# A change to a kernel

A Trainium2 kernel in Tile for eight cores. Each change is traced through the code before it is run; then its result is given, and at the end why.

## The inputs

From the reference program:

~~~python
D_MODEL = 2048
BATCH = 1
SEQ = 128
DEPTH = 1
DEC_BATCH = 1
DEC_SEQ = 256
PAST_LEN = 128
GRID_W = 64
HEAD_DIM = 128
W_A = D_MODEL // 4
W_B = D_MODEL // 4
W_C = D_MODEL // 4
W_D = D_MODEL // 4
N_HEADS_A = W_A // HEAD_DIM
N_HEADS_B = W_B // HEAD_DIM
N_GROUPS_D = 4
GROUP_D = W_D // N_GROUPS_D
POOL_WINDOWS = (2, 4, 8, 16)
CHUNK_A = 64
CHUNK_B = 128
CONV_W = 3
D_FF = 5632
EPS = 1e-6
SPLIT_SIZES = (W_A,) * 5 + (W_B,) * 2 + (W_C,) * 3 + (W_D,)
D_IN = sum(SPLIT_SIZES)
SPLIT_POINTS = [int(v) for v in np.cumsum(SPLIT_SIZES)[:-1]]
kernel_name = 'hymba_style_diffusion_hgrn2_sgu_conv_pool_step'
_first_inputs = setup_float32
_narrow_inputs = setup_float32
~~~

The reference program's inputs, by name, type and shape, before any split over the cores:

~~~text
x_prompt: bfloat16 [1, 128, 2048]
x_sample: bfloat16 [1, 256, 2048]
c: bfloat16 [1, 2048]
state_hgrn: bfloat16 [1, 1, 2, 4, 128, 128]
c_ctx: bfloat16 [2048]
w_ada: bfloat16 [1, 2048, 12288]
b_ada: bfloat16 [1, 12288]
norm_mix: bfloat16 [1, 2048]
norm_ffn: bfloat16 [1, 2048]
w_in: bfloat16 [1, 2048, 5632]
lb_logits: bfloat16 [1, 2, 512]
hgrn_norm: bfloat16 [1, 512]
sgu_norm: bfloat16 [1, 512]
w_sgu: bfloat16 [1, 4, 128, 128]
b_sgu: bfloat16 [1, 4, 128]
w_conv_c: bfloat16 [1, 3, 512]
w_pool: bfloat16 [1, 4, 128, 128]
pool_scale: bfloat16 [1, 512]
w_out: bfloat16 [1, 2048, 2048]
w_up: bfloat16 [1, 2048, 11264]
w_conv_ffn: bfloat16 [1, 3, 11264]
w_down: bfloat16 [1, 5632, 2048]
norm_final: bfloat16 [2048]
~~~

## The kernel

This version passes the check below. Parts that the changes do not touch are left out, as marked.

~~~python
import numpy as np
import ml_dtypes
import concourse.bass as bass
import concourse.tile as tile
from concourse import libnrt
from concourse import mybir
BF = mybir.dt.bfloat16
F32 = mybir.dt.float32
U8 = mybir.dt.uint8
AF = mybir.ActivationFunctionType
OP = mybir.AluOpType
AX = mybir.AxisListType
EPS = 1e-6
GROUPS = [list(range(8))]
def input_shard_spec():
    return {}
def _pos_table():
    q = 512
    freq = np.exp(-np.log(10000.0) * np.arange(q, dtype=np.float32) / q).astype(np.float32)
    r = np.arange(4, dtype=np.float32)[:, None] * freq[None]
    c = np.arange(64, dtype=np.float32)[:, None] * freq[None]
    ra = np.concatenate([np.sin(r), np.cos(r)], -1)
    ca = np.concatenate([np.sin(c), np.cos(c)], -1)
    ta = ra.T.reshape(8, 128, 4).transpose(1, 0, 2).reshape(128, 32)
    tb = ca.T.reshape(8, 128, 64).transpose(1, 0, 2).reshape(128, 512)
    return np.concatenate([ta, tb], 1).astype(ml_dtypes.bfloat16)
def _band(T, w):
    m = np.zeros((T, T), np.float32)
    for t in range(T):
        lo, hi = max(t - w // 2, 0), min(t + w // 2, T)
        m[t, lo:hi] = 1.0 / (hi - lo)
        m[t, t] -= 1.0
    return m.T
def _band_table():
    out = np.zeros((4, 128, 640), np.float32)
    for g, w in enumerate((2, 4, 8, 16)):
        out[g, :, :128] = _band(128, w)
        b = _band(256, w)
        out[g, :, 128:384] = b[:128]
        out[g, :, 384:640] = b[128:]
    return out.reshape(512, 640).astype(ml_dtypes.bfloat16)
LEVELS = (1, 2, 4, 8, 16, 32, 64)
def _mask_table():
    i = np.arange(128)
    out = np.zeros((128, 7, 128), np.uint8)
    for n, m in enumerate(LEVELS):
        same = (i[:, None] // (2 * m)) == (i[None, :] // (2 * m))
        other = (i[:, None] // m) != (i[None, :] // m)
        out[:, n, :] = (same & other)
    return out.reshape(128, 7 * 128)
def view(t, off, dims):
    a = t[:]
    return bass.AP(a.tensor, a.offset + off, [list(a.ap[0])] + [list(d) for d in dims])
def kernel(tc, ins, outs):
    nc = tc.nc
    V, S, G, T = nc.vector, nc.scalar, nc.gpsimd, nc.tensor
# ... lines 57 to 59 left out
    identd = nc.inline_tensor(np.eye(128, dtype=np.float32).astype(ml_dtypes.bfloat16), name="ident_tab")
    wq = []
    hold = []
    def wload(out, in_, eng=None):
        i = (eng or nc.sync).dma_start(out, in_)
        if hold:
            tc.add_manual_dep(i.ins, hold.pop().ins.name,
                              mybir.DependencyInfo(mybir.DependencyClass.Sync, mybir.DependencyReason.DATA),
                              reason="hold")
        if len(wq) >= 3:
            tc.add_manual_dep(i.ins, wq[-3].ins.name,
                              mybir.DependencyInfo(mybir.DependencyClass.Sync, mybir.DependencyReason.DATA),
                              reason="pace")
        wq.append(i)
        return i
    import contextlib
    es = contextlib.ExitStack()
    with es:
        pers = es.enter_context(tc.tile_pool(name="pers", bufs=1))
        psb = es.enter_context(tc.tile_pool(name="psb", bufs=5, space=bass.MemoryType.PSUM))
        pst = es.enter_context(tc.tile_pool(name="pst", bufs=3, space=bass.MemoryType.PSUM))
        def big():
            return psb.tile([128, 512], F32, name="big")
        def sml():
            return pst.tile([128, 512], F32, name="sml")
        def bigb():
            return psb.tile([128, 1024], BF, name="bigb", tag="big")
        def smlb():
            return pst.tile([128, 1024], BF, name="smlb", tag="sml")
        ET = mybir.EngineType
        man = tc.manual_schedule(engines={ET.PE, ET.DVE, ET.Activation, ET.SP, ET.Pool})
        man.__enter__()
        warm = pers.tile([128, 512], BF, name="warm")
        V.memset(warm[:], 0.0)
        epst = pers.tile([128, 1], F32, name="epst")
        V.memset(epst[:], EPS)
        scr = pers.tile([128, 2], F32, name="scr")
        V.memset(scr[:], 0.0)
        ident = pers.tile([128, 128], BF, name="ident")
        nc.sync.dma_start(ident[:], identd[:])
        vp = pers.tile([32, 128], BF, name="vp")
        vb = pers.tile([8, 256], BF, name="vb")
        vw = pers.tile([3, 2, 704], BF, name="vw")
        vwc = pers.tile([3, 2, 64], BF, name="vwc")
        vh = pers.tile([6, 128], BF, name="vh")
        def table(fn):
            S.activation(scr[:, 1:2], scr[:, 0:1], fn)
        early_cm = tc.tile_pool(name="early", bufs=1)
        early = early_cm.__enter__()
        xna = early.tile([128, 3, 2048], BF, name="xna", tag="xh")
# ... lines 110 to 115 left out
        post = early.tile([128, 544], BF, name="post")
# ... lines 117 to 123 left out
        kap = hd % 2
        oth = 1 - kap
        pair = pid // 4
        def heat(n):
            ps = big()
            for _ in range(n):
                T.matmul(ps[:], warm[:, 0:128], warm[:])
        heat(7)
        e1 = early.tile([128, 8, 8], F32, name="e1")
        cc1 = tc.collective(replica_groups=GROUPS, shared_outs=[e1[:]], sems=1)
        cc = cc1.__enter__()
        ones = pers.tile([128, 128], BF, name="ones")
        G.memset(ones[:], 1.0)
        ones32 = pers.tile([128, 128], F32, name="ones32")
        G.memset(ones32[:], 1.0)
        mhalf = pers.tile([128, 3], F32, name="mhalf")
# ... lines 140 to 144 left out
        wa1 = early.tile([128, 16, 2, 256], BF, name="wa1", tag="wa1")
# ... lines 146 to 148 left out
        win = early.tile([128, 16, 3, 256], BF, name="win")
# ... lines 150 to 163 left out
        def rsqrt3(ssq, n, name, pool, dt=F32):
            t = pool.tile([128, 3], F32, name=name + "_t")
            V.tensor_scalar(t[:], ssq, 1.0 / n, EPS, OP.mult, OP.add)
            r = pool.tile([128, 3], dt, name=name + "_r")
            G.tensor_tensor(r[:], t[:], mhalf[:], OP.pow)
            return r
        def rsqrt3a(ssq, n, name, pool, dt=F32):
            t = pool.tile([128, 3], F32, name=name + "_t")
            S.activation(t[:], ssq, AF.Sqrt, bias=epst[:], scale=1.0 / n)
            r = pool.tile([128, 3], dt, name=name + "_r")
            with nc.allow_low_precision(reason="row factor enters a bf16 matmul"):
                V.reciprocal(r[:], t[:])
            return r
        xT = early.tile([128, 16, 384], BF, name="xT", tag="xTm")
        posx = early.tile([128, 2, 8, 2, 64], BF, name="posx", tag="posx")
        for c in range(2):
            V.tensor_copy(posx[:, c], view(post, c * 2, [[4, 8], [1, 2], [0, 64]]))
        id32 = pers.tile([128, 128], F32, name="id32")
# ... lines 182 to 200 left out
        def squares(c):
            for k in range(16):
                sl = xT[:, k, c * 128:(c + 1) * 128]
                T.matmul(gram[:, c * 128:(c + 1) * 128], sl, sl, start=(k == 0), stop=(k == 15))
# ... lines 205 to 213 left out
        vpT = pers.tile([128, 48], F32, name="vpT")
        V.tensor_copy(vpT[:], vps[:, 0:48])
        vbT = vpT[:, 32:48].rearrange("p (j m) -> p m j", j=2)
        cvT = pers.tile([128, 32], BF, name="cvT")
        S.activation(cvT[:], vpT[:, 0:32], AF.Silu)
        table(AF.Sqrt)
        cvk = cvT[:].rearrange("p (v k) -> p k v", v=2)
        squares(0)
        gd = early.tile([128, 3, 128], F32, name="gd", tag="gd")
        V.tensor_tensor(gd[:], gram[:, 0:384].rearrange("p (c t) -> p c t", c=3),
                        id32[:].unsqueeze(1).to_broadcast([128, 3, 128]), OP.mult)
        ssq1 = early.tile([128, 3], F32, name="ssq1")
        V.reduce_sum(ssq1[:], gd[:], axis=AX.X)
        r1 = rsqrt3a(ssq1[:], 2048.0, "r1", early, BF)
        mp = sml()
        def gemv1(m, g):
            for k in range(g * 4, g * 4 + 4):
                for j in range(2):
                    mj = m * 2 + j
                    T.matmul(mp[:, mj * 2:mj * 2 + 2], wa1[:, k, m, j * 128:(j + 1) * 128], cvk[:, k, :],
                             start=(m == 1 and k == 0 and j == 0), stop=(m == 0 and k == 15 and j == 1))
        for g in range(4):
            gemv1(1, g)
# ... lines 237 to 240 left out
            T.matmul(rps[:, c * 128:(c + 1) * 128], r1[:, c:c + 1].to_broadcast([128, 128]), ident[:])
        for g in range(2, 4):
            gemv1(0, g)
        heat(12)
        rb1 = early.tile([128, 384], BF, name="rb1")
        S.copy(rb1[:], rps[:, 0:384])
        hT = early.tile([128, 16, 384], BF, name="hT", tag="xh")
        def norm_h(g, E=V):
            E.tensor_tensor(hT[:, g * 4:(g + 1) * 4, :], xT[:, g * 4:(g + 1) * 4, :],
                            rb1[:].unsqueeze(1).to_broadcast([128, 4, 384]), OP.mult)
        norm_h(0)
        pay1 = early.tile([128, 2, 2, 2], F32, name="pay1")
        V.tensor_tensor(pay1[:], mp[:, 0:8].rearrange("p (m j v) -> p m j v", m=2, v=2),
                        vbT[:, 0:2, :].unsqueeze(3).to_broadcast([128, 2, 2, 2]), OP.add)
        ipay = V.scalar_tensor_tensor(pay1[:, 1], pay1[:, 1], 1.0,
                                      vbT[:, 6, :].unsqueeze(2).to_broadcast([128, 2, 2]), OP.add, OP.mult)
        norm_h(1)
        norm_h(2)
        cc.remote_dma_broadcast_einops(e1[:], pay1[:].rearrange("p m j v -> p (m j v)"), remote_sem=cc.sems[0],
                                       repeat="R p f -> S p R f")
        norm_h(3, G)
        cc.wait_inc(cc.sems[0], 16, acquire=[e1[:]])
        cc1.__exit__(None, None, None)
        xown = pers.tile([128, 2, 384], BF, name="xown")
        G.tensor_copy(xown[:], xT[:, bass.ds(pid * 2, 2), :])
        Z0 = early.tile([128, 2, 384], F32, name="Z0")
        Z1 = early.tile([128, 2, 384], BF, name="Z1")
        Z2 = early.tile([128, 2, 384], BF, name="Z2")
        zs0 = early.tile([128, 384], F32, name="zs0")
        zs1 = early.tile([128, 384], BF, name="zs1")
        zs2 = early.tile([128, 384], BF, name="zs2")
        mine = early.tile([128, 2, 384], BF, name="mine")
        md_s = early.tile([128, 384], BF, name="md_s")
        e2 = early.tile([128, 8, 4], F32, name="e2")
        mo = early.tile([128, 2, 8, 384], BF, name="mo", tag="wa1")
        ccm = tc.collective(replica_groups=GROUPS, sems=7,
                            shared_outs=[Z0[:], Z1[:], Z2[:], mine[:], e2[:], mo[:, 0], mo[:, 1]])
        cx = ccm.__enter__()
        def send(dst, src, sem, flip, roles=(0, 1)):
            for arm in tc.SwitchCoreId([ET.Pool], n=128):
                r = arm.logical % 8
                if r % 2 not in roles:
                    continue
                phys = libnrt.logical_to_physical_core_id(arm.logical - r + (r ^ flip), arm.node_id_4)
                peer = libnrt.PhysicalAddress.from_phys(phys, node_id=arm.node_id_4)
                cx.remote_dma(dst((r >> 1) & 1), src, remote_sem=cx.sems[sem], pid=peer.pnc, routing_id=peer.rid,
                              dma_engine_mask=libnrt.get_dma_mask_from_physical(int(arm) % 128, phys))
# ... lines 288 to 293 left out
        maskt = early.tile([128, 7, 128], U8, name="maskt")
        gq(maskt[:], maskd[:].rearrange("p (l s) -> p l s", l=7))
        wsgu = early.tile([128, 128], BF, name="wsgu")
        gq(wsgu[:], ins["w_sgu"][0].rearrange("g c o -> (g c) o")[bass.ds(hd * 128, 128), :])
        s0 = early.tile([128, 2, 128], BF, name="s0")
        wpool = early.tile([128, 128], BF, name="wpool")
        bsg = early.tile([128, 128], BF, name="bsg")
        band = early.tile([128, 640], BF, name="band")
        nfb = pers.tile([128, 256], BF, name="nfb")
        def more_operands():
            gq(wpool[:], ins["w_pool"][0].rearrange("g c o -> (g c) o")[bass.ds(hd * 128, 128), :])
            gq(band[:], bandd[bass.ds(hd * 128, 128), :])
            gq(s0[:], ins["state_hgrn"][0, 0].rearrange("d h k v -> (h k) d v")[bass.ds(hd * 128, 128), :, :])
            gq(bsg[:], ins["b_sgu"][0, bass.ds(hd, 1), :].to_broadcast([128, 128]))
            gq(nfb[:], ins["norm_final"][bass.ds(pid * 256, 256)].unsqueeze(0).to_broadcast([128, 256]))
        wout = pers.tile([128, 16, 256], BF, name="wout")
# ... lines 310 to 312 left out
        wa2 = early.tile([128, 16, 3, 256], BF, name="wa2")
        wa3 = pers.tile([128, 16, 256], BF, name="wa3")
# ... lines 315 to 320 left out
        for first, n in ((0, 2), (2, 2)):
            for m in (1, 0):
                wt = pers.tile([128, 16, n * 128], BF, name=f"wup{m}_{first}")
                wupt[first, m] = wt
                for q in range(n):
                    wup[m * 5 + first + q] = (wt, q)
        def load_up(first, n, ms=(1, 0)):
            for m in ms:
                wt = wupt[first, m]
                for g in range(4):
                    wload(wt[:, g * 4:(g + 1) * 4, :],
                          wupv[:, g * 4:(g + 1) * 4, bass.ds(pid * 704 + m * 5632 + first * 128, n * 128)])
        KB = early.tile([128, 8, 2, 384], BF, name="KB", tag="xTm")
        QB = early.tile([128, 2, 384], BF, name="QB", tag="posx")
        k0 = early.tile([128, 384], BF, name="k0")
        q0 = early.tile([128, 384], BF, name="q0")
        Fm = [early.tile([128, 2, 384 // m], F32, name=f"F{m}") for m in LEVELS + (128,)]
        vg = early.tile([128, 384], BF, name="vg")
        pc = early.tile([128, 387], F32, name="pc")
        G.memset(pc[:], 0.0)
        st = early.tile([128, 4], F32, name="st")
        G.memset(st[:], 0.0)
        stout = pers.tile([128, 2, 128], BF, name="stout")
        G.memset(stout[:], 0.0)
        def blk(s, k, z, half):
            T.matmul(z[:, 0:384], win[:, k, s, bass.ds(half * 128, 128)], hT[:, k, :], start=(k == 0), stop=(k == 15))
        zP, zO = big(), big()
        for k in range(16):
            R, j = k // 2, k % 2
            for v, (lo, hi) in enumerate(((0, 128), (128, 384))):
                sc, sh = e1[:, R, 4 + j * 2 + v:5 + j * 2 + v], e1[:, R, j * 2 + v:1 + j * 2 + v]
                if k % 3 == 0 and k < 15:
                    S.activation(hT[:, k, lo:hi], hT[:, k, lo:hi], AF.Identity, bias=sh, scale=sc)
                else:
                    V.tensor_scalar(hT[:, k, lo:hi], hT[:, k, lo:hi], sc, sh, OP.mult, OP.add)
        for k in range(16):
            blk(0, k, zP, oth)
            if k % 2:
                blk(0, k // 2, zO, kap)
        V.tensor_copy(zs0[:], zP[:, 0:384])
        send(lambda q: Z0[:, q], zs0[:], 0, 2)
        cx.wait_inc(cx.sems[0], 16, acquire=[Z0[:]])
        more_operands()
        for k in range(8, 16):
            blk(0, k, zO, kap)
        def sel(t, off, m):
            return view(t, off, [[2 * m, 384 // (2 * m)], [384 + m, 2], [1, m]])
        def unsel(t, off, m):
            return view(t, off + m, [[2 * m, 384 // (2 * m)], [384 - m, 2], [1, m]])
        def kstep(E, n):
            m = LEVELS[n]
            E.tensor_tensor(sel(KB, (n + 1) * 768, m), sel(KB, n * 768, m),
                            view(Fm[n], 1, [[2, 192 // m], [384 // m - 1, 2], [0, m]]), OP.mult)
            E.tensor_copy(unsel(KB, (n + 1) * 768, m), unsel(KB, n * 768, m))
        def fstep(n):
            f4 = Fm[n][:].rearrange("p d (b h) -> p d b h", h=2)
            V.tensor_tensor(Fm[n + 1][:], f4[:, :, :, 0], f4[:, :, :, 1], OP.mult)
        z1 = big()
        with tc.If(role == 0) as cmp:
            table(AF.Sigmoid)
            own, rcv = bass.ds(kap, 1), bass.ds(oth, 1)
            zo1 = zO[:, 0:384].unsqueeze(1)
            S.activation(Fm[0][:, own, :], zo1, AF.Sigmoid)
            S.activation(Fm[0][:, rcv, :], Z0[:, rcv, :], AF.Sigmoid)
            S.activation(KB[:, 0, own, :], zo1, AF.Sigmoid, scale=-1.0)
            S.activation(KB[:, 0, rcv, :], Z0[:, rcv, :], AF.Sigmoid, scale=-1.0)
            zq = z1
            for k in range(16):
                blk(1, k, zq, kap)
            fstep(0)
            fstep(1)
            kstep(V, 0)
            kstep(V, 1)
            kstep(G, 2)
        with cmp.Else():
            table(AF.Gelu_apprx_tanh)
            S.copy(Z0[:, bass.ds(kap, 1), :], zO[:, 0:384].unsqueeze(1))
            S.activation(vg[:], Z0[:, 0, :], AF.Gelu_apprx_tanh)
            uP = z1
            for k in range(16):
                blk(1, k, uP, oth)
            vsq = early.tile([128, 384], BF, name="vsq")
            V.tensor_tensor(vsq[:], vg[:], vg[:], OP.mult)
            sp = sml()
            for c in range(3):
                T.matmul(sp[:, c:c + 1], vsq[:, c * 128:(c + 1) * 128], ones[:, 0:1])
            V.tensor_copy(st[:, 0:3], sp[:, 0:3])
            S.copy(zs1[:], uP[:, 0:384])
            send(lambda q: Z1[:, q], zs1[:], 1, 2)
        cx.remote_dma_broadcast_einops(e2[:], st[:], remote_sem=cx.sems[4], repeat="R p f -> S p R f")
        cx.wait_inc(cx.sems[4], 16, acquire=[e2[:]])
        vqT = pers.tile([128, 56], F32, name="vqT")
        def columns():
            vqs = smlb()
            for i in range(10):
                T.transpose(vqs[:, 4 * i:4 * i + 3], vw[:, i // 5, (i % 5) * 128:(i % 5 + 1) * 128], ident[0:3, 0:3])
            T.transpose(vqs[:, 40:43], vwc[:].rearrange("t m c -> t (m c)"), ident[0:3, 0:3])
            T.transpose(vqs[:, 48:54], vh[:, :], ident[0:6, 0:6])
            V.tensor_copy(vqT[:, 0:44].rearrange("p (i t) -> p i t", t=4)[:, :, 0:3],
                          vqs[:, 0:44].rearrange("p (i t) -> p i t", t=4)[:, :, 0:3])
            V.tensor_copy(vqT[:, 48:54], vqs[:, 48:54])
        with tc.If(role == 0) as cmp:
            table(AF.Sigmoid)
            V.tensor_tensor(QB[:, 1, :], zq[:, 0:384], Fm[0][:, 0, :], OP.mult)
            V.tensor_tensor(QB[:, 0, :], zq[:, 0:384], Fm[0][:, 1, :], OP.mult)
            S.copy(q0[:], zq[:, 0:384])
            V.tensor_tensor(k0[:], KB[:, 0, 0, :], KB[:, 0, 1, :], OP.add)
            for n in range(2, 7):
                fstep(n)
            kstep(G, 3)
            kstep(G, 4)
            AT = early.tile([128, 3, 128], BF, name="AT")
            Vn = early.tile([128, 3, 128], BF, name="Vn")
            sgm = early.tile([128, 384], F32, name="sgm")
            gsg = early.tile([128, 384], F32, name="gsg")
            yP, yO = big(), big()
            todo = [(k, yP, oth) for k in range(16)] + [(k, yO, kap) for k in range(16)]
            def fill(cnt):
                for _ in range(cnt):
                    if not todo:
                        return
                    k, z, half = todo.pop(0)
                    blk(2, k, z, half)
                    if k == 15 and half is oth:
                        S.copy(zs2[:], z[:, 0:384])
                        send(lambda q: Z2[:, q], zs2[:], 2, 2)
                        cx.wait_inc(cx.sems[2], 16, acquire=[Z2[:]])
                        for n in range(5, 7):
                            kstep(G, n)
                    elif k == 15:
                        S.copy(Z2[:, bass.ds(kap, 1), :], z[:, 0:384].unsqueeze(1))
                        S.activation(sgm[:], Z2[:, 1, :], AF.Sigmoid)
            def merge(n, sp):
                m = LEVELS[n]
                s3 = sp[:, 0:384].rearrange("p (c t) -> p c t", c=3)
                if m <= 16:
                    V.copy_predicated(AT[:], maskt[:, n, :].unsqueeze(1).to_broadcast([128, 3, 128]), s3)
                else:
                    for b in range(0, 128, 2 * m):
                        S.copy(AT[b:b + m, :, b + m:b + 2 * m], s3[b:b + m, :, b + m:b + 2 * m])
                        S.copy(AT[b + m:b + 2 * m, :, b:b + m], s3[b + m:b + 2 * m, :, b:b + m])
            fill(5)
            last = None
            for n, m in enumerate(LEVELS):
                nb = 128 // (2 * m)
                sp = sml()
                for c in range(3):
                    for h in (1, 0):
                        T.matmul(view(sp, c * 128 + h * m, [[2 * m, nb], [1, m]]), KB[:, n, 1 - h, c * 128:(c + 1) * 128],
                                 view(QB, h * 384 + c * 128 + h * m, [[2 * m, nb], [1, m]]))
                V.tensor_tensor(sel(QB, 0, m), sel(QB, 0, m),
                                view(Fm[n], 384 // m + 1, [[2, 192 // m], [-384 // m - 1, 2], [0, m]]), OP.mult)
                if n == 0:
                    sd = sml()
                    for c in range(3):
                        T.matmul(sd[:, c * 128:(c + 1) * 128], k0[:, c * 128:(c + 1) * 128], q0[:, c * 128:(c + 1) * 128])
                    V.tensor_tensor(AT[:], sd[:, 0:384].rearrange("p (c t) -> p c t", c=3),
                                    ident[:].unsqueeze(1).to_broadcast([128, 3, 128]), OP.mult)
                    columns()
                if last is not None:
                    merge(*last)
                last = (n, sp)
                fill(5)
            merge(*last)
            vps2 = smlb()
            for c in range(3):
                T.transpose(vps2[:, c * 128:(c + 1) * 128], Z2[:, 0, c * 128:(c + 1) * 128], ident[:])
            S.copy(Vn[:], vps2[:, 0:384].rearrange("p (c t) -> p c t", c=3))
            table(AF.Sqrt)
            qf2 = early.tile([128, 128], BF, name="qf2")
            qb2 = early.tile([128, 128], BF, name="qb2")
            V.tensor_scalar(qf2[:], QB[:, 1, 256:384], Fm[7][:, 0, 1:2], None, OP.mult)
            V.tensor_scalar(qb2[:], QB[:, 0, 128:256], Fm[7][:, 1, 2:3], None, OP.mult)
            sx = sml()
            T.matmul(sx[:, 0:128], KB[:, 7, 0, 128:256], QB[:, 1, 256:384])
            T.matmul(sx[:, 128:256], KB[:, 7, 1, 256:384], QB[:, 0, 128:256])
            ATx = early.tile([128, 2, 128], BF, name="ATx")
            V.tensor_copy(ATx[:], sx[:, 0:256].rearrange("p (c t) -> p c t", c=2))
            O = big()
            T.matmul(O[:, 128:256], s0[:, 0, :], QB[:, 1, 128:256], start=True, stop=False)
            T.matmul(O[:, 128:256], s0[:, 1, :], qb2[:], start=False, stop=False)
            T.matmul(O[:, 128:256], Vn[:, 2, :], ATx[:, 1, :], start=False, stop=False)
            T.matmul(O[:, 128:256], Vn[:, 1, :], AT[:, 1, :], start=False, stop=True)
            T.matmul(O[:, 256:384], s0[:, 0, :], qf2[:], start=True, stop=False)
            T.matmul(O[:, 256:384], s0[:, 1, :], QB[:, 0, 256:384], start=False, stop=False)
            T.matmul(O[:, 256:384], Vn[:, 1, :], ATx[:, 0, :], start=False, stop=False)
            T.matmul(O[:, 256:384], Vn[:, 2, :], AT[:, 2, :], start=False, stop=True)
            T.matmul(O[:, 0:128], Vn[:, 0, :], AT[:, 0, :])
            osq = early.tile([128, 384], BF, name="osq")
            S.activation(osq[:], O[:, 0:384], AF.Square)
            V.scalar_tensor_tensor(gsg[:], Z2[:, 1, :], vqT[:, 48:49], sgm[:], OP.mult, OP.mult)
            so3 = sml()
            for c in range(3):
                T.matmul(so3[:, c:c + 1], osq[:, c * 128:(c + 1) * 128], ones[:, 0:1])
            ks = smlb()
            T.transpose(ks[:, 0:128], KB[:, 7, 0, 0:128], ident[:])
            T.transpose(ks[:, 128:256], KB[:, 7, 1, 0:128], ident[:])
            on = early.tile([128, 384], F32, name="on", tag="gd")
            V.tensor_tensor(on[:], O[:, 0:384], gsg[:], OP.mult)
            ro = rsqrt3a(so3[:, 0:3], 128.0, "ro", early, BF)
            rop = sml()
            for c in range(3):
                T.matmul(rop[:, c * 128:(c + 1) * 128], ro[:, c:c + 1].to_broadcast([128, 128]), ident[:])
            V.tensor_tensor(mine[:, 1, :], on[:], rop[:, 0:384], OP.mult)
            kN = early.tile([128, 2, 128], BF, name="kN")
            S.copy(kN[:], ks[:, 0:256].rearrange("p (c t) -> p c t", c=2))
            sps = sml()
            T.matmul(sps[:, 0:128], kN[:, 0, :], Vn[:, 0, :])
            T.matmul(sps[:, 128:256], kN[:, 1, :], Vn[:, 0, :])
            S.copy(stout[:], sps[:, 0:256].rearrange("p (c t) -> p c t", c=2))
            cx.wait_inc(cx.sems[3], 16, acquire=[mine[:, 0]])
        with cmp.Else():
            table(AF.Gelu_apprx_tanh)
            cx.wait_inc(cx.sems[1], 16, acquire=[Z1[:]])
            uO = big()
            for k in range(16):
                blk(1, k, uO, kap)
            S.copy(Z1[:, bass.ds(kap, 1), :], uO[:, 0:384].unsqueeze(1))
            columns()
            wps = smlb()
# ... lines 541 to 543 left out
            wsT = early.tile([128, 128], BF, name="wsT")
            V.tensor_copy(wsT[:], wps[:, 0:128])
            ssv = early.tile([128, 3], F32, name="ssv")
            V.reduce_sum(ssv[:], view(e2, 4, [[1, 3], [8, 4]]), axis=AX.X)
            rv = rsqrt3(ssv[:], 512.0, "rv", early)
            wP = big()
            for k in range(16):
                blk(2, k, wP, oth)
            S.copy(zs2[:], wP[:, 0:384])
            yp = sml()
            for c in range(3):
                T.matmul(yp[:, c * 128:(c + 1) * 128], Z1[:, 1, c * 128:(c + 1) * 128], wpool[:])
            yN = early.tile([128, 3, 128], BF, name="yN")
            V.tensor_copy(yN[:], yp[:, 0:384].rearrange("p (c t) -> p c t", c=3))
            wO = big()
            for k in range(4):
                blk(2, k, wO, kap)
            dp = sml()
            T.matmul(dp[:, 0:128], yN[:, 0, :], band[:, 0:128])
            T.matmul(dp[:, 128:384], yN[:, 1, :], band[:, 128:384], start=True, stop=False)
            T.matmul(dp[:, 128:384], yN[:, 2, :], band[:, 384:640], start=False, stop=True)
            for k in range(4, 16):
                blk(2, k, wO, kap)
            S.activation(md_s[:], dp[:, 0:384], AF.Copy, scale=vqT[:, 50:51])
            send(lambda q: Z2[:, q], zs2[:], 2, 2)
            cx.wait_inc(cx.sems[2], 16, acquire=[Z2[:]])
            send(lambda q: mine[:, 0], md_s[:], 3, 1, roles=(1,))
            V.tensor_tensor(pc[:, 1:129], Z0[:, 1, 0:128], Z1[:, 0, 0:128], OP.mult)
            V.tensor_tensor(pc[:, 130:386], Z0[:, 1, 128:384], Z1[:, 0, 128:384], OP.mult)
            c1 = early.tile([128, 385], F32, name="c1")
            S.activation(c1[:], pc[:, 1:386], AF.Copy, scale=vqT[:, 52:53])
            V.scalar_tensor_tensor(c1[:], pc[:, 0:385], vqT[:, 51:52], c1[:], OP.mult, OP.add)
            V.scalar_tensor_tensor(c1[:], pc[:, 2:387], vqT[:, 53:54], c1[:], OP.mult, OP.add)
            vN = early.tile([128, 3, 128], BF, name="vN")
            for c in range(3):
                V.tensor_scalar(vN[:, c, :], wps[:, 128 + c * 128:256 + c * 128], rv[:, c:c + 1], None, OP.mult)
            mx = sml()
            for c in range(3):
                T.matmul(mx[:, c * 128:(c + 1) * 128], vN[:, c, :], wsT[:])
            t1 = early.tile([128, 3, 128], F32, name="t1")
            V.scalar_tensor_tensor(t1[:], mx[:, 0:384].rearrange("p (c t) -> p c t", c=3), vqT[:, 49:50],
                                   bsg[:].unsqueeze(1).to_broadcast([128, 3, 128]), OP.mult, OP.add)
            S.copy(Z2[:, bass.ds(kap, 1), :], wO[:, 0:384].unsqueeze(1))
            ug = early.tile([128, 384], F32, name="ug")
            S.activation(ug[:], Z2[:, 0, :], AF.Gelu_apprx_tanh)
            mc = early.tile([128, 384], BF, name="mc")
            V.tensor_tensor(mc[:, 0:128], c1[:, 0:128], Z2[:, 1, 0:128], OP.mult)
            V.tensor_tensor(mc[:, 128:384], c1[:, 129:385], Z2[:, 1, 128:384], OP.mult)
            G.tensor_copy(mine[:, 0, :], mc[:])
            V.tensor_tensor(mine[:, 1, :], t1[:].rearrange("p c t -> p (c t)"), ug[:], OP.mult)
        for i in range(2):
            cx.remote_dma_broadcast_einops(mo[:, i], mine[:, i, :], remote_sem=cx.sems[5 + i], repeat="R p f -> S p R f")
        mark = pers.tile([128, 2], F32, name="mark")
        hold.append(G.memset(mark[:, 0:1], 0.0))
        load_up(0, 2, (1,))
        for i in range(2):
            cx.wait_inc(cx.sems[5 + i], 16, acquire=[mo[:, i]])
        ccm.__exit__(None, None, None)
        def gemv2(ps, m, g, first, last):
            for k in range(g * 4, g * 4 + 4):
                for j in range(2):
                    mj = m * 2 + j
                    T.matmul(ps[:, mj * 2:mj * 2 + 2], wa2[:, k, m, j * 128:(j + 1) * 128], cvk[:, k, :],
                             start=(first and k == 0 and j == 0), stop=(last and k == 15 and j == 1))
        mp2 = sml()
        for m in range(3):
            for g in range(4):
                gemv2(mp2, m, g, m == 0, m == 2)
                if g % 2:
                    heat(1)
        order = [(0, R) for R in range(8)] + [(1, R) for R in range(8)]
        m2s = [big(), big()]
        def s2_half(half):
            for j in range(2):
                for i, R in half:
                    kt = ((12, 8), (0, 4))[i][R % 2] + R // 2
                    T.matmul(m2s[j][:, 0:384], wout[:, kt, j * 128:(j + 1) * 128], mo[:, i, R, :],
                             start=((i, R) == order[0]), stop=((i, R) == order[-1]))
        s2_half(order[:8])
        md = pers.tile([128, 3, 2, 2], F32, name="md")
        V.tensor_tensor(md[:], mp2[:, 0:12].rearrange("p (m j v) -> p m j v", m=3, v=2),
                        vbT[:, 2:5, :].unsqueeze(3).to_broadcast([128, 3, 2, 2]), OP.add)
        a2 = pers.tile([128, 2, 2], F32, name="a2")
        V.scalar_tensor_tensor(a2[:], md[:, 2], 1.0, vbT[:, 7, :].unsqueeze(2).to_broadcast([128, 2, 2]),
                               OP.add, OP.mult)
        ag = pers.tile([128, 2, 2], F32, name="ag")
        V.tensor_tensor(ag[:], md[:, 0], a2[:], OP.mult)
        xa = pers.tile([128, 2, 384], F32, name="xa")
        SG = ((0, 128), (128, 384))
        for j in range(2):
            for v, (lo, hi) in enumerate(SG):
                S.activation(xa[:, j, lo:hi], xown[:, j, lo:hi], AF.Copy, scale=a2[:, j, v:v + 1])
        x1 = pers.tile([128, 2, 384], F32, name="x1")
        pay2f = [pers.tile([128, 193], F32, name="pay2a"), pers.tile([128, 193], F32, name="pay2b")]
        pays = pers.tile([128, 4], F32, name="pays")
# ... lines 639 to 641 left out
        x1q = pers.tile([128, 2, 384], BF, name="x1q")
        s2_half(order[8:])
        for j in range(2):
# ... lines 645 to 648 left out
            for v, (lo, hi) in enumerate(SG):
                V.scalar_tensor_tensor(x1[:, j, lo:hi], m2s[j][:, lo:hi], md[:, 0, j, v:v + 1], xown[:, j, lo:hi],
                                       OP.mult, OP.add)
            S.activation(x1q[:, j, :], x1[:, j, :], AF.Square)
        table(AF.Sqrt)
        sp1 = sml()
        for c in range(3):
            for j in range(2):
                T.matmul(sp1[:, c:c + 1], x1q[:, j, c * 128:(c + 1) * 128], ones[:, 0:1], start=(j == 0), stop=(j == 1))
        V.tensor_copy(pays[:, 0:3], sp1[:, 0:3])
        heat(2)
        early_cm.__exit__(None, None, None)
        late = es.enter_context(tc.tile_pool(name="late", bufs=1, reuse_waits="tile"))
        wdn = late.tile([128, 5, 8, 256], BF, name="wdn")
        wdn5 = late.tile([128, 4, 256], BF, name="wdn5")
        e3f = [late.tile([128, 8, 193], F32, name="e3a"), late.tile([128, 8, 193], F32, name="e3b")]
        e3 = [e3f[0][:].bitcast(BF), e3f[1][:].bitcast(BF)]
        e3s = late.tile([128, 8, 4], F32, name="e3s")
        with tc.collective(replica_groups=GROUPS, shared_outs=[e3f[0][:], e3f[1][:], e3s[:]], sems=3) as cc:
# ... lines 668 to 671 left out
            for j in range(2):
                cc.wait_inc(cc.sems[j], 16, acquire=[e3f[j][:]])
            cc.wait_inc(cc.sems[2], 16, acquire=[e3s[:]])
        load_up(0, 2, (0,))
        load_up(2, 2)
        for g in range(4):
            wload(wa3[:, g * 4:(g + 1) * 4, :], wada[:, g * 4:(g + 1) * 4, 5, bass.ds(pid * 256, 256)])
        for m in (1, 0):
            wt = late.tile([128, 16, 128], BF, name=f"wup{m}_4")
            wupt[4, m] = wt
            wup[m * 5 + 4] = (wt, 0)
        load_up(4, 1)
        wupc = late.tile([128, 16, 2, 64], BF, name="wupc")
        for m in range(2):
            for g in range(2):
                wload(wupc[:, g * 8:(g + 1) * 8, m, :], wupv[:, g * 8:(g + 1) * 8, bass.ds(pid * 704 + m * 5632 + 640, 64)])
        wdv = ins["w_down"][0].rearrange("(r f) c -> r f c", r=8)
        for R in range(8):
            wload(wdn[:, :, R, :], wdv[R, 0:640, bass.ds(pid * 256, 256)].rearrange("(i p) c -> p i c", p=128))
# ... lines 691 to 693 left out
        rb2 = late.tile([128, 384], F32, name="rb2")
        x1n = late.tile([128, 3, 256], F32, name="x1n")
        def residual_columns():
                for c in range(3):
                    ps = sml()
                    for j in range(2):
                        T.transpose(ps[:, j * 128:(j + 1) * 128], x1[:, j, c * 128:(c + 1) * 128], id32[:])
                    S.copy(x1n[:, c, :], ps[:, 0:256])
        def row_scale():
            rps2 = sml()
            for c in range(3):
                T.matmul(rps2[:, c * 128:(c + 1) * 128], r2[:, c:c + 1].to_broadcast([128, 128]), ident[:])
            S.copy(rb2[:], rps2[:, 0:384])
        def tap(t, i):
            return vqT[:, 4 * i + t:4 * i + t + 1]
        wsum = pers.tile([128, 11], F32, name="wsum")
        V.reduce_sum(wsum[:], vqT[:, 0:44].rearrange("p (i t) -> p i t", t=4)[:, :, 0:3], axis=AX.X)
        work = es.enter_context(tc.tile_pool(name="work", bufs=2, reuse_waits="tile"))
        eact = late.tile([128, 5, 8, 384], BF, name="eact")
        eact5 = late.tile([64, 8, 384], BF, name="eact5")
        g2b = pers.tile([128, 2, 256], F32, name="g2b")
        def ffn_gate():
# ... lines 716 to 720 left out
            g2 = pers.tile([128, 2, 2], F32, name="g2")
            V.tensor_tensor(g2[:], mp3[:, 0:4].rearrange("p (j v) -> p j v", v=2),
                            vbT[:, 5, :].unsqueeze(2).to_broadcast([128, 2, 2]), OP.add)
            dgg = pers.tile([128, 2, 2, 128], BF, name="dgg")
# ... lines 725 to 728 left out
        def ffn_gate_rows(dgg):
            gps = sml()
            T.matmul(gps[:], ones[:], dgg[:].rearrange("p v j c -> p (v j c)"))
            S.copy(g2b[:], gps[:].rearrange("p (v c) -> p v c", v=2))
        ups = {}
        def up_half(i, z, j):
            for R in range(8):
                k = R * 2 + j
                if i < 10:
                    wt, q = wup[i]
                    w = wt[:, k, q * 128:(q + 1) * 128]
                else:
                    w = wupc[:, k, :, :].rearrange("p m c -> p (m c)")
                T.matmul(z[:, 0:386], w, e3[j][:, R, 0:386], start=(k == 0), stop=(k == 15))
        def up_begin(i):
            ups[i] = big()
            up_half(i, ups[i], 0)
        def up_tile(i, second=True):
            u = work.tile([128, 388], F32, name="u", bufs=3)
# ... lines 748 to 754 left out
            cb = work.tile([128, 2], F32, name="cb", bufs=4)
            V.tensor_scalar(cb[:], z[:, 384:386], wsum[:, i:i + 1], None, OP.mult)
            t = work.tile([128, 386], F32, name="t", bufs=4)
# ... lines 758 to 761 left out
        acts = [late.tile([128, 384], BF, name=f"act{i}") for i in range(5)] + [late.tile([64, 384], BF, name="act5")]
        SEG = ((0, 128, 0, 0), (128, 384, 130, 1))
        est = late.tile([128, 8, 256], BF, name="est")
        with tc.collective(replica_groups=GROUPS, shared_outs=[eact[:, i] for i in range(5)] + [eact5[:], est[:]], sems=7) as cc:
            with tc.manual_schedule(engines={ET.PE, ET.Activation, ET.DVE}):
                up_begin(5)
                up_begin(0)
                ssq2 = pers.tile([128, 3], F32, name="ssq2")
# ... lines 770 to 775 left out
                for i in (0, 1, 2, 3, 5, 4):
                    if i == 3:
                        dgg = ffn_gate()
                    if i == 5:
# ... lines 780 to 782 left out
                        sgt = work.tile([128, 384], F32, name="sgt")
# ... lines 784 to 793 left out
                    sgt = work.tile([128, 384], F32, name="sgt")
# ... lines 795 to 807 left out
            for i in range(5):
                cc.wait_inc(cc.sems[i], 16, acquire=[eact[:, i]])
            cc.wait_inc(cc.sems[5], 16, acquire=[eact5[:]])
            cc.wait_inc(cc.sems[6], 16, acquire=[est[:]])
        so = outs[2][0, 0].rearrange("d h k v -> k h d v")
        for h in range(4):
            nc.sync.dma_start(so[:, h], est[:, 2 * h, :].rearrange("p (d v) -> p d v", d=2))
        fin = [late.tile([128, 8, 129], F32, name=f"fin{c}") for c in range(2)] \
            + [late.tile([128, 8, 65], F32, name=f"fin{c}") for c in (2, 3)]
        outv = [outs[0][0], outs[1][0, 0:128, :], outs[1][0, 128:256, :]]
        e5m = late.tile([128, 4, 384], BF, name="e5m")
        ssf = late.tile([128, 2], F32, name="ssf")
        def down(y, c, lo, n, parts, first, last):
            sl = slice(c * 128, (c + 1) * 128)
            seq = [(i, R) for i in parts for R in range(8 if i < 5 else 4)]
            for q, (i, R) in enumerate(seq):
                lhs = eact[:, i, R, sl] if i < 5 else e5m[:, R, sl]
                rhs = wdn[:, i, R, lo:lo + n] if i < 5 else wdn5[:, R, lo:lo + n]
                T.matmul(y[:, 0:n], lhs, rhs, start=first and q == 0, stop=last and q == len(seq) - 1)
        def residual(y, slot, c, lo, n, cc):
            x2 = work.tile([128, 256], F32, name="x2")
            V.tensor_tensor(x2[:, 0:n], y[:, 0:n], g2b[:, min(c, 1), lo:lo + n], OP.mult)
            V.tensor_tensor(x2[:, 0:n], x2[:, 0:n], x1n[:, c, lo:lo + n], OP.add)
            pf = work.tile([128, 129], F32, name="pf")
            V.tensor_tensor(pf[:, 0:n // 2].bitcast(BF), x2[:, 0:n], nfb[:, lo:lo + n], OP.mult)
            jk = work.tile([128, 256], F32, name="jk")
            S.activation(jk[:, 0:n], x2[:, 0:n], AF.Square, accum_out=pf[:, n // 2:n // 2 + 1])
            cc.remote_dma_broadcast_einops(fin[slot][:], pf[:, 0:n // 2 + 1], remote_sem=cc.sems[slot],
                                           repeat="R p f -> S p R f")
        def factor(sm):
            rr = work.tile([128, 1], F32, name="rr")
            S.activation(rr[:], sm, AF.Sqrt, bias=epst[:], scale=1.0 / 2048.0)
            V.reciprocal(rr[:], rr[:])
            return rr
        def finish(c):
            sm = work.tile([128, 1], F32, name="sm")
            V.reduce_sum(sm[:], fin[c][:, :, 128], axis=AX.X)
            rr = factor(sm[:])
            yo = work.tile([128, 8, 256], BF, name="yo")
            for hf in range(2):
                V.tensor_scalar(yo[:, hf * 4:(hf + 1) * 4, :], fin[c][:, hf * 4:(hf + 1) * 4, 0:128].bitcast(BF), rr[:], None, OP.mult)
                nc.sync.dma_start(outv[c][:, hf * 1024:(hf + 1) * 1024],
                                  yo[:, hf * 4:(hf + 1) * 4, :].rearrange("p r c -> p (r c)"))
        with tc.collective(replica_groups=GROUPS, shared_outs=[f[:] for f in fin], sems=4) as cc, \
# ... lines 852 to 864 left out
            down(yb, 2, 128, 128, (0, 1, 2, 3, 5, 4), True, True)
            cc.wait_inc(cc.sems[0], 16, acquire=[fin[0][:]])
            finish(0)
            residual(ya, 2, 2, 0, 128, cc)
            residual(yb, 3, 2, 128, 128, cc)
            cc.wait_inc(cc.sems[1], 16, acquire=[fin[1][:]])
            finish(1)
            for h in range(2):
                cc.wait_inc(cc.sems[2 + h], 16, acquire=[fin[2 + h][:]])
                V.reduce_sum(ssf[:, h:h + 1], fin[2 + h][:, :, 64], axis=AX.X)
            sm = work.tile([128, 1], F32, name="sm")
            V.tensor_tensor(sm[:], ssf[:, 0:1], ssf[:, 1:2], OP.add)
            rr = factor(sm[:])
            yo = work.tile([128, 8, 256], BF, name="yo")
            def piece(h, lo):
                return yo[:, lo:lo + 4, h * 128:(h + 1) * 128], fin[2 + h][:, lo:lo + 4, 0:64].bitcast(BF)
# ... lines 881 to 891 left out
~~~

## The check

Each version is built for the chip and then run in the instruction-level simulator with its race detector on. The run must end, and the outputs must be finite and agree with the reference within bounds. A version can fail by a data race, a semaphore race, a deadlock, NaN or inf, wrong values, a read of memory that it has not written, or a refusal by the build. The simulator fills memory that was never written with NaN and refuses most reads of bytes that still belong to an earlier tile. Tile gives a tile its slot at its first write; tiles of one tag take their slots in the order in which the code first writes them, while other ready work may be reordered; a deadlock over slots is found when the kernel is built. The race detector takes semaphore waits and drains, with what follows from them, as order. Queue order serves between TensorE's matmuls and transposes, except in the row-tile case below; on another engine it does not order a compute instruction's write after an earlier compute instruction's read, whatever the distance. It also counts as data races, when nothing orders them, two engines on one PSUM bank and 32-partition quadrant, reads included; two matmuls from different row tiles of one tiling mode into one bank and quadrant; and two Pool instructions in which different Q7 cores both read or both write the same 16 partitions, the cores being counted from each operand's start partition. A wait on an engine's compute instruction covers its earlier compute instructions. Most reads of SBUF or PSUM bytes last written under another tensor's name are refused, padding included.

## Change 1, to the kernel above

~~~diff
--- before.py
+++ after.py
@@ -66,8 +66,8 @@
             tc.add_manual_dep(i.ins, hold.pop().ins.name,
                               mybir.DependencyInfo(mybir.DependencyClass.Sync, mybir.DependencyReason.DATA),
                               reason="hold")
-        if len(wq) >= 3:
-            tc.add_manual_dep(i.ins, wq[-3].ins.name,
+        if len(wq) >= 4:
+            tc.add_manual_dep(i.ins, wq[-4].ins.name,
                               mybir.DependencyInfo(mybir.DependencyClass.Sync, mybir.DependencyReason.DATA),
                               reason="pace")
         wq.append(i)
@@ -76,7 +76,8 @@
     es = contextlib.ExitStack()
     with es:
         pers = es.enter_context(tc.tile_pool(name="pers", bufs=1))
-        psb = es.enter_context(tc.tile_pool(name="psb", bufs=5, space=bass.MemoryType.PSUM))
+        psb = es.enter_context(tc.tile_pool(name="psb", bufs=4, space=bass.MemoryType.PSUM))
+        psx = es.enter_context(tc.tile_pool(name="psx", bufs=1, space=bass.MemoryType.PSUM))
         pst = es.enter_context(tc.tile_pool(name="pst", bufs=3, space=bass.MemoryType.PSUM))
         def big():
             return psb.tile([128, 512], F32, name="big")
@@ -241,7 +242,7 @@
             T.matmul(rps[:, c * 128:(c + 1) * 128], r1[:, c:c + 1].to_broadcast([128, 128]), ident[:])
         for g in range(2, 4):
             gemv1(0, g)
-        heat(12)
+        heat(9)
         rb1 = early.tile([128, 384], BF, name="rb1")
         S.copy(rb1[:], rps[:, 0:384])
         hT = early.tile([128, 16, 384], BF, name="hT", tag="xh")
@@ -349,7 +350,7 @@
             R, j = k // 2, k % 2
             for v, (lo, hi) in enumerate(((0, 128), (128, 384))):
                 sc, sh = e1[:, R, 4 + j * 2 + v:5 + j * 2 + v], e1[:, R, j * 2 + v:1 + j * 2 + v]
-                if k % 3 == 0 and k < 15:
+                if k in (0, 3, 6, 8, 11, 13):
                     S.activation(hT[:, k, lo:hi], hT[:, k, lo:hi], AF.Identity, bias=sh, scale=sc)
                 else:
                     V.tensor_scalar(hT[:, k, lo:hi], hT[:, k, lo:hi], sc, sh, OP.mult, OP.add)
@@ -390,8 +391,6 @@
             fstep(0)
             fstep(1)
             kstep(V, 0)
-            kstep(V, 1)
-            kstep(G, 2)
         with cmp.Else():
             table(AF.Gelu_apprx_tanh)
             S.copy(Z0[:, bass.ds(kap, 1), :], zO[:, 0:384].unsqueeze(1))
@@ -410,6 +409,13 @@
         cx.remote_dma_broadcast_einops(e2[:], st[:], remote_sem=cx.sems[4], repeat="R p f -> S p R f")
         cx.wait_inc(cx.sems[4], 16, acquire=[e2[:]])
         vqT = pers.tile([128, 56], F32, name="vqT")
+        def gemv2(ps, m, g, first, last):
+            for k in range(g * 4, g * 4 + 4):
+                for j in range(2):
+                    mj = m * 2 + j
+                    T.matmul(ps[:, mj * 2:mj * 2 + 2], wa2[:, k, m, j * 128:(j + 1) * 128], cvk[:, k, :],
+                             start=(first and k == 0 and j == 0), stop=(last and k == 15 and j == 1))
+        mp2 = psx.tile([128, 512], F32, name="mp2")
         def columns():
             vqs = smlb()
             for i in range(10):
@@ -424,9 +430,9 @@
             V.tensor_tensor(QB[:, 1, :], zq[:, 0:384], Fm[0][:, 0, :], OP.mult)
             V.tensor_tensor(QB[:, 0, :], zq[:, 0:384], Fm[0][:, 1, :], OP.mult)
             S.copy(q0[:], zq[:, 0:384])
+            kstep(V, 1)
             V.tensor_tensor(k0[:], KB[:, 0, 0, :], KB[:, 0, 1, :], OP.add)
-            for n in range(2, 7):
-                fstep(n)
+            kstep(G, 2)
             kstep(G, 3)
             kstep(G, 4)
             AT = early.tile([128, 3, 128], BF, name="AT")
@@ -459,7 +465,7 @@
                     for b in range(0, 128, 2 * m):
                         S.copy(AT[b:b + m, :, b + m:b + 2 * m], s3[b:b + m, :, b + m:b + 2 * m])
                         S.copy(AT[b + m:b + 2 * m, :, b:b + m], s3[b + m:b + 2 * m, :, b:b + m])
-            fill(5)
+            fill(9)
             last = None
             for n, m in enumerate(LEVELS):
                 nb = 128 // (2 * m)
@@ -471,6 +477,8 @@
                 V.tensor_tensor(sel(QB, 0, m), sel(QB, 0, m),
                                 view(Fm[n], 384 // m + 1, [[2, 192 // m], [-384 // m - 1, 2], [0, m]]), OP.mult)
                 if n == 0:
+                    for q in range(2, 7):
+                        fstep(q)
                     sd = sml()
                     for c in range(3):
                         T.matmul(sd[:, c * 128:(c + 1) * 128], k0[:, c * 128:(c + 1) * 128], q0[:, c * 128:(c + 1) * 128])
@@ -480,7 +488,7 @@
                 if last is not None:
                     merge(*last)
                 last = (n, sp)
-                fill(5)
+                fill(4)
             merge(*last)
             vps2 = smlb()
             for c in range(3):
@@ -496,6 +504,7 @@
             T.matmul(sx[:, 128:256], KB[:, 7, 1, 256:384], QB[:, 0, 128:256])
             ATx = early.tile([128, 2, 128], BF, name="ATx")
             V.tensor_copy(ATx[:], sx[:, 0:256].rearrange("p (c t) -> p c t", c=2))
+            V.scalar_tensor_tensor(gsg[:], Z2[:, 1, :], vqT[:, 48:49], sgm[:], OP.mult, OP.mult)
             O = big()
             T.matmul(O[:, 128:256], s0[:, 0, :], QB[:, 1, 128:256], start=True, stop=False)
             T.matmul(O[:, 128:256], s0[:, 1, :], qb2[:], start=False, stop=False)
@@ -506,9 +515,12 @@
             T.matmul(O[:, 256:384], Vn[:, 1, :], ATx[:, 0, :], start=False, stop=False)
             T.matmul(O[:, 256:384], Vn[:, 2, :], AT[:, 2, :], start=False, stop=True)
             T.matmul(O[:, 0:128], Vn[:, 0, :], AT[:, 0, :])
+            for g in range(4):
+                gemv2(mp2, 0, g, True, False)
             osq = early.tile([128, 384], BF, name="osq")
-            S.activation(osq[:], O[:, 0:384], AF.Square)
-            V.scalar_tensor_tensor(gsg[:], Z2[:, 1, :], vqT[:, 48:49], sgm[:], OP.mult, OP.mult)
+            oc = early.tile([128, 384], F32, name="oc")
+            V.tensor_copy(oc[:], O[:, 0:384])
+            V.tensor_tensor(osq[:], oc[:], oc[:], OP.mult)
             so3 = sml()
             for c in range(3):
                 T.matmul(so3[:, c:c + 1], osq[:, c * 128:(c + 1) * 128], ones[:, 0:1])
@@ -516,7 +528,8 @@
             T.transpose(ks[:, 0:128], KB[:, 7, 0, 0:128], ident[:])
             T.transpose(ks[:, 128:256], KB[:, 7, 1, 0:128], ident[:])
             on = early.tile([128, 384], F32, name="on", tag="gd")
-            V.tensor_tensor(on[:], O[:, 0:384], gsg[:], OP.mult)
+            heat(1)
+            V.tensor_tensor(on[:], oc[:], gsg[:], OP.mult)
             ro = rsqrt3a(so3[:, 0:3], 128.0, "ro", early, BF)
             rop = sml()
             for c in range(3):
@@ -546,6 +559,12 @@
             ssv = early.tile([128, 3], F32, name="ssv")
             V.reduce_sum(ssv[:], view(e2, 4, [[1, 3], [8, 4]]), axis=AX.X)
             rv = rsqrt3(ssv[:], 512.0, "rv", early)
+            V.tensor_tensor(pc[:, 1:129], Z0[:, 1, 0:128], Z1[:, 0, 0:128], OP.mult)
+            V.tensor_tensor(pc[:, 130:386], Z0[:, 1, 128:384], Z1[:, 0, 128:384], OP.mult)
+            c1 = early.tile([128, 385], F32, name="c1")
+            S.activation(c1[:], pc[:, 1:386], AF.Copy, scale=vqT[:, 52:53])
+            V.scalar_tensor_tensor(c1[:], pc[:, 0:385], vqT[:, 51:52], c1[:], OP.mult, OP.add)
+            V.scalar_tensor_tensor(c1[:], pc[:, 2:387], vqT[:, 53:54], c1[:], OP.mult, OP.add)
             wP = big()
             for k in range(16):
                 blk(2, k, wP, oth)
@@ -562,18 +581,8 @@
             T.matmul(dp[:, 0:128], yN[:, 0, :], band[:, 0:128])
             T.matmul(dp[:, 128:384], yN[:, 1, :], band[:, 128:384], start=True, stop=False)
             T.matmul(dp[:, 128:384], yN[:, 2, :], band[:, 384:640], start=False, stop=True)
-            for k in range(4, 16):
+            for k in range(4, 8):
                 blk(2, k, wO, kap)
-            S.activation(md_s[:], dp[:, 0:384], AF.Copy, scale=vqT[:, 50:51])
-            send(lambda q: Z2[:, q], zs2[:], 2, 2)
-            cx.wait_inc(cx.sems[2], 16, acquire=[Z2[:]])
-            send(lambda q: mine[:, 0], md_s[:], 3, 1, roles=(1,))
-            V.tensor_tensor(pc[:, 1:129], Z0[:, 1, 0:128], Z1[:, 0, 0:128], OP.mult)
-            V.tensor_tensor(pc[:, 130:386], Z0[:, 1, 128:384], Z1[:, 0, 128:384], OP.mult)
-            c1 = early.tile([128, 385], F32, name="c1")
-            S.activation(c1[:], pc[:, 1:386], AF.Copy, scale=vqT[:, 52:53])
-            V.scalar_tensor_tensor(c1[:], pc[:, 0:385], vqT[:, 51:52], c1[:], OP.mult, OP.add)
-            V.scalar_tensor_tensor(c1[:], pc[:, 2:387], vqT[:, 53:54], c1[:], OP.mult, OP.add)
             vN = early.tile([128, 3, 128], BF, name="vN")
             for c in range(3):
                 V.tensor_scalar(vN[:, c, :], wps[:, 128 + c * 128:256 + c * 128], rv[:, c:c + 1], None, OP.mult)
@@ -583,6 +592,14 @@
             t1 = early.tile([128, 3, 128], F32, name="t1")
             V.scalar_tensor_tensor(t1[:], mx[:, 0:384].rearrange("p (c t) -> p c t", c=3), vqT[:, 49:50],
                                    bsg[:].unsqueeze(1).to_broadcast([128, 3, 128]), OP.mult, OP.add)
+            for k in range(8, 16):
+                blk(2, k, wO, kap)
+            for g in range(4):
+                gemv2(mp2, 0, g, True, False)
+            S.activation(md_s[:], dp[:, 0:384], AF.Copy, scale=vqT[:, 50:51])
+            send(lambda q: Z2[:, q], zs2[:], 2, 2)
+            cx.wait_inc(cx.sems[2], 16, acquire=[Z2[:]])
+            send(lambda q: mine[:, 0], md_s[:], 3, 1, roles=(1,))
             S.copy(Z2[:, bass.ds(kap, 1), :], wO[:, 0:384].unsqueeze(1))
             ug = early.tile([128, 384], F32, name="ug")
             S.activation(ug[:], Z2[:, 0, :], AF.Gelu_apprx_tanh)
@@ -595,22 +612,11 @@
             cx.remote_dma_broadcast_einops(mo[:, i], mine[:, i, :], remote_sem=cx.sems[5 + i], repeat="R p f -> S p R f")
         mark = pers.tile([128, 2], F32, name="mark")
         hold.append(G.memset(mark[:, 0:1], 0.0))
-        load_up(0, 2, (1,))
+        load_up(0, 2)
         for i in range(2):
             cx.wait_inc(cx.sems[5 + i], 16, acquire=[mo[:, i]])
         ccm.__exit__(None, None, None)
-        def gemv2(ps, m, g, first, last):
-            for k in range(g * 4, g * 4 + 4):
-                for j in range(2):
-                    mj = m * 2 + j
-                    T.matmul(ps[:, mj * 2:mj * 2 + 2], wa2[:, k, m, j * 128:(j + 1) * 128], cvk[:, k, :],
-                             start=(first and k == 0 and j == 0), stop=(last and k == 15 and j == 1))
-        mp2 = sml()
-        for m in range(3):
-            for g in range(4):
-                gemv2(mp2, m, g, m == 0, m == 2)
-                if g % 2:
-                    heat(1)
+        heat(4)
         order = [(0, R) for R in range(8)] + [(1, R) for R in range(8)]
         m2s = [big(), big()]
         def s2_half(half):
@@ -620,6 +626,9 @@
                     T.matmul(m2s[j][:, 0:384], wout[:, kt, j * 128:(j + 1) * 128], mo[:, i, R, :],
                              start=((i, R) == order[0]), stop=((i, R) == order[-1]))
         s2_half(order[:8])
+        for m in (2, 1):
+            for g in range(4):
+                gemv2(mp2, m, g, False, m == 1)
         md = pers.tile([128, 3, 2, 2], F32, name="md")
         V.tensor_tensor(md[:], mp2[:, 0:12].rearrange("p (m j v) -> p m j v", m=3, v=2),
                         vbT[:, 2:5, :].unsqueeze(3).to_broadcast([128, 3, 2, 2]), OP.add)
@@ -672,7 +681,6 @@
             for j in range(2):
                 cc.wait_inc(cc.sems[j], 16, acquire=[e3f[j][:]])
             cc.wait_inc(cc.sems[2], 16, acquire=[e3s[:]])
-        load_up(0, 2, (0,))
         load_up(2, 2)
         for g in range(4):
             wload(wa3[:, g * 4:(g + 1) * 4, :], wada[:, g * 4:(g + 1) * 4, 5, bass.ds(pid * 256, 256)])
~~~

### Trace

1. Hunks in diff order.
- `wload`: pace distance 3 becomes 4 (`wq[-4]`).
- PSUM pools: `psb` 5 to 4, new `psx` with 1, `pst` 3.
- `heat(12)` becomes `heat(9)`.
- The engine choice for the `hT` affine: k in (0, 3, 6, 8, 11, 13) on ScalarE.
- First role-0 arm: `kstep(V, 1)` and `kstep(G, 2)` leave it.
- `gemv2` is defined earlier; `mp2` comes from `psx`.
- Second role-0 arm: `kstep(V, 1)` and `kstep(G, 2)` arrive, the `fstep` loop over 2..6 leaves; `KB`, `Fm`.
- `fill(5)` becomes `fill(9)`, then 4 per level; the `fstep` loop reappears inside `if n == 0:`.
- `gsg` moves up; `gemv2(mp2, 0, ...)` after `O`; `oc` is new in `early`, `osq` and `on` read it; `heat(1)` is added.
- Else arm: the `pc`/`c1` block moves up; `md_s`, both sends and the wait on sems[2] move down; the `wO` matmuls are split; `gemv2(mp2, 0, ...)` is added.
- After the arms: `load_up(0, 2)` loads both m; the old `gemv2` block becomes `heat(4)` plus m = 2, 1; the later `load_up(0, 2, (0,))` goes.

2. Pace. With `len(wq) >= 4`, the fifth load depends on `wq[-4]`, the second load; the fourth load (len 3) has no edge. The index is always in range and points backward, so no cycle arises. Data order rests on the tiles' own dependencies.

3. PSUM space. 4 + 1 + 3 = 8 banks of 2 KiB, which is the number of banks per partition in the Trainium skill's PSUM page. It fits.

4. Do four `big` slots suffice in the arms? At the start of the second role-0 arm `z1` is live; its last read is `S.copy(q0[:], zq[:, 0:384])`. `zO` was last read in the first arm. Then `yP`, `yO` and `O` follow: four with `z1`. `yP` frees at the `zs2` copy and `yO` at the `Z2` and `O`-preceding copies, before `heat(1)` takes a slot. In the Else arm `uP`, which is `z1`, is last read by the `zs1` copy; then `uO`, `wP`, `wO` follow: four with `z1`. No wait cycle shows there. The `up_tile` internals are partly left out and are not judged.

5. Does `pst` still serve the Else arm? `wps` lives until `vN`, `yp` until `yN`, `dp` now until `md_s`, and `mx` until `t1`. When `mx` is first written, `vN` has read `wps` and `yN` has read `yp`, so of three slots only `dp` is still held. No deadlock.

6. `hT` affine. Each k is handled exactly once, by either branch, and the `e1` columns are unchanged: k = 0 uses R = 0, j = 0; k = 8 uses R = 4, j = 0; k = 15 goes to VectorE. The values do not change beyond rounding.

7. `mp2` accumulation. In each arm `gemv2(mp2, 0, g, True, False)` sets `start` only at k = 0, j = 0, which clears the bits of the whole bank; the other column pair j = 1 (columns 2:4) overwrites on first touch. Later `for m in (2, 1)` writes columns 8:12 and 4:8 without `start`, onto cleared bits, so the first touch overwrites and later ones add. Columns 0:4 stay. `stop` falls at m = 1, k = 15, j = 1. The bank is in `psx` alone, so no other group clears its bits. Only one arm runs per core. The `wa2` loads are not printed; the only unprinted region between its declaration and the arms is directly after it, except three lines in the Else arm, so the source of the bytes cannot be fully read off the text. No fault is shown.

8. The K chain, the riskiest move. Definitions: `kstep` level n reads `view(Fm[n], 1, ...)` and writes `KB` level n + 1; `fstep(n)` writes `Fm[n + 1]` from `Fm[n]`. In the first arm `Fm[0]` comes from the sigmoids, `fstep(0)` writes `Fm[1]`, and `fstep(1)` writes `Fm[2]`. `kstep(V, 0)` fills `KB` level 1.

9. Second arm in code order:
- `kstep(V, 1)` reads `Fm[1]`: written. `KB` level 2 results.
- `kstep(G, 2)` reads `Fm[2]`: written. `KB` level 3 results.
- `kstep(G, 3)` reads `Fm[3]`. Who wrote it? Its only writer is `fstep(2)`.
- `kstep(G, 4)` reads `Fm[4]`, written only by `fstep(3)`.

Before the change `for n in range(2, 7): fstep(n)` stood above these lines. Now `for q in range(2, 7): fstep(q)` stands inside `if n == 0:` of the level loop, after `kstep(G, 3)`, `kstep(G, 4)`, `fill(9)` and the first `QB` update.

10. Could dependency tracking reorder it? Dependencies follow the order in which the code makes accesses, so the read of `Fm[3]` comes first and the later `fstep(2)` is at most a write after that read. These engines are also inside `manual_schedule`. Could the bytes come from elsewhere? `Fm` is `early.tile([128, 2, 384 // m], F32, name=f"F{m}")`, a separate name per level without a shared tag; `Fm[3]` is `F8`, 2 x 48 fp32, and no other printed line writes it. A tile receives its slot at its first write, so at this read `F8` has neither data nor a placed slot. The suspicion is not closed: a read of memory that was never written.

11. Consequence if it ran on: `KB` levels 4 and 5 would take NaN from `F8` and `F16` and spread into `AT` and `O`. The read itself comes earlier.

12. Other consumers of the moved `fstep`s. The `QB` update at n = 0 uses `Fm[0]`; n = 1 uses `Fm[1]`; from n = 2 on, `Fm` has been written in the n = 0 trip. `fill(9)` then 4 per level: 13 popped after n = 0, 17 after n = 1, so the sixteenth `yP` block, with `kstep(G, 5)` and `kstep(G, 6)`, comes at n = 1, after `fstep`. In total 9 + 7 x 4 = 37, which covers 32 blocks. These close.

13. `oc` and `gsg`. `V.tensor_copy(oc[:], O[:, 0:384])` has one PSUM input, legal on VectorE; `osq` and `on` read `oc` from SBUF. `gsg` reads `sgm`, set when the 32nd block pops (9 + 4 x 6 = 33, at n = 5), and `vqT`, set by `columns()` at n = 0. Both precede. `oc` adds 384 x 4 = 1536 bytes per partition; the full sum cannot be formed with tiles left out.

14. Else arm moves. `pc` reads `Z0[:, 1]` and `Z1[:, 0]`, both halves filled by the sends acquired and the `S.copy` into `kap`. `vqT` follows `columns()`. The sends keep their semaphores 2 and 3, with the `Z2` wait right after its send; role 0's wait on sems[3] still has its sender.

15. `load_up(0, 2)`: m = 1 then 0 into separate `pers` tiles, the first held behind the `mark` memset. The later load of m = 0 is gone, so the tile is loaded once.

16. Weighing. The certain fault, met in the role-0 arm on every schedule, is `kstep(G, 3)` reading `Fm[3]` before `fstep(2)` writes it, with `kstep(G, 4)` on `Fm[4]` next. NaN is only its consequence, and a build refusal over the missing slot would name the same read. The forecast is a read of unwritten memory.

Verdict before the run: it reads memory that it has not written, or goes out of bounds (chance of passing: 3 in 100).

### Result

The version read memory that it had not written, or went out of bounds.

~~~text
concourse.bass_interp.WorkerFailure: Worker process crashed during simulation: 1 (exit code 1), 3 (exit code 1), 5 (exit code 1), 7 (exit code 1)
Worker 1 raised RuntimeError: Attempt to read data for sbuf tensor F8_465 (id: 67) accessed memory that's uninitialized
(The other workers' errors are in this exception's `raised`, and on stderr.)
~~~

## Trying a fix

Step 9 found it: the message's `F8` is `Fm[3]`, read by `kstep(G, 3)` before `fstep(2)`. A repair must put both Pool steps, 3 and 4, behind the `fstep` loop. Moving them keeps that loop in the n = 0 trip, as the change intended.

~~~diff
--- before.py
+++ after.py
@@ -434,6 +434,4 @@
             V.tensor_tensor(k0[:], KB[:, 0, 0, :], KB[:, 0, 1, :], OP.add)
             kstep(G, 2)
-            kstep(G, 3)
-            kstep(G, 4)
             AT = early.tile([128, 3, 128], BF, name="AT")
             Vn = early.tile([128, 3, 128], BF, name="Vn")
@@ -480,4 +478,6 @@
                     for q in range(2, 7):
                         fstep(q)
+                    kstep(G, 3)
+                    kstep(G, 4)
                     sd = sml()
                     for c in range(3):
~~~

`Fm[3]` to `Fm[7]` are now written before steps 3 and 4 read them. `KB` level 4 is needed at n = 3's output only by the matmuls of n = 4, and steps 5 and 6 follow in the n = 1 fill, at 17 popped blocks. No tile or slot is added, and the build passed before. The risk left is a race or a wrong value in the moved `mp2`, `c1` or send lines, which the crash hid. Chance of passing: 84 in 100.

The patched version passed the check.

The run confirms the cure in the simulator; the patched version was not run on a chip. The cause's "A repair must put both Pool steps, 3 and 4, behind the `fstep` loop" is too strict: `fstep(2)` and `fstep(3)` ahead of them would do. The forecast's "at 17 popped blocks" should read at the sixteenth. Its "only by the matmuls of n = 4" is false: `kstep(G, 4)` reads `KB` level 4 too. The patch gives up issuing both steps before `fill(9)`.

## Why change 1 failed

Tile's dependencies follow the order in which the code makes its accesses, so a write that stands later can only be ordered after the read, never before it. Here the reader is `kstep(G, 3)`, and `fstep(2)`, the only writer of `Fm[3]`, now stands below it. Before the change the loop `for n in range(2, 7):` stood above both Pool steps. A chip would be harmed: the decay factors of levels 3 and 4 would be whatever bytes lay in that SBUF.

The trace in hindsight. Steps 8 to 10 decided it, by finding the only writer of `Fm[3]` and placing it after the reader. Step 4 is loose: "`yO` at the `Z2` and `O`-preceding copies" should read the `Z2` copy alone, since `S.copy(Z2[:, bass.ds(kap, 1), :], z[:, 0:384].unsqueeze(1))` is the last read of `yO`. Step 2 is false in one place: at the fifth load `wq` holds four entries, so `wq[-4]` is the first load, not the second; the edge still points backward. Step 12's counts hold: 9 + 4 = 13, then 17, and 37 in all. Its "from n = 2 on" is off by one: `Fm[2]` is written by `fstep(1)` in the first arm, and the n = 0 trip writes `Fm[3]` to `Fm[7]`. The first result settles the doubt in step 10, but not its "nor a placed slot": the kernel was built, and it was the simulator that found the bytes unwritten. The patched version keeps `mp2`, `heat(1)`, `oc` and the moved Else-arm lines as change 1 wrote them, so its pass bears out steps 4, 7, 13 and 14 in the simulator on those points. That includes the bytes of `wa2`, whose loads step 7 could not see.

To carry over. When a producer loop is moved later, list for each iteration the first reader in code order, on every engine, and check that iteration's write still stands above it.
